# A change to a kernel

A Trainium2 kernel in Tile for eight cores. Each change is traced through the code before it is run; then its result is given, and at the end why.

## The inputs

From the reference program:

~~~python
D_MODEL = 1024
BATCH = 1
SEQ = 1024
DEPTH = 2
CHUNK = 64
N_META = 16
EPS = 1e-6
GLA_HEADS = 4
GLA_DV = D_MODEL // 2 // GLA_HEADS
GLA_DK = GLA_DV // 2
GLA_LOWRANK = 16
GLA_TAU = 16.0
FOX_DH = 64
FOX_HEADS = D_MODEL // 2 // FOX_DH
Q_BLOCK = 128
FORGET_BIAS_INIT = 4.0
D_FF = 128 * (-(-8 * D_MODEL // (3 * 128)))
CONV_W = 3
GLA_WIDTH = GLA_HEADS * GLA_DV
FOX_WIDTH = FOX_HEADS * FOX_DH
MIX_WIDTH = GLA_WIDTH + FOX_WIDTH
IN_SIZES = (GLA_HEADS * GLA_DK, GLA_HEADS * GLA_DK, GLA_WIDTH, GLA_WIDTH, GLA_LOWRANK,
            FOX_WIDTH, FOX_WIDTH, FOX_WIDTH, FOX_HEADS)
N_IN = sum(IN_SIZES)
kernel_name = "hymba_style_gla_fox_convffn_streaming"
_drawn_inputs = setup_float32
def setup_float32(seed: int = 0) -> dict:
    key = jax.random.key(0)
    ks = jax.random.split(key, 16)
    def nrm(k, shape, scale):
        return jax.random.normal(k, shape, jnp.float32) * scale
    return {
        'x': nrm(ks[0], (BATCH, SEQ, D_MODEL), 1.0),
        'meta_tokens': nrm(ks[1], (N_META, D_MODEL), 1.0),
        'attn_norm': 1.0 + nrm(ks[2], (DEPTH, D_MODEL), 0.02),
        'w_in': nrm(ks[3], (DEPTH, D_MODEL, N_IN), D_MODEL ** -0.5),
        'w_alpha_up': nrm(ks[4], (DEPTH, GLA_LOWRANK, GLA_HEADS * GLA_DK), GLA_LOWRANK ** -0.5),
        'b_alpha': nrm(ks[5], (DEPTH, GLA_HEADS * GLA_DK), 0.1),
        'b_forget': FORGET_BIAS_INIT + nrm(ks[6], (DEPTH, FOX_HEADS), 0.5),
        'gla_norm': 1.0 + nrm(ks[7], (DEPTH, GLA_WIDTH), 0.02),
        'fox_norm': 1.0 + nrm(ks[8], (DEPTH, FOX_WIDTH), 0.02),
        'w_out': nrm(ks[9], (DEPTH, MIX_WIDTH, D_MODEL), MIX_WIDTH ** -0.5),
        'ffn_norm': 1.0 + nrm(ks[10], (DEPTH, D_MODEL), 0.02),
        'w_up': nrm(ks[11], (DEPTH, D_MODEL, 2 * D_FF), D_MODEL ** -0.5),
        'conv_w': nrm(ks[12], (DEPTH, CONV_W, 2 * D_FF), CONV_W ** -0.5),
        'conv_b': nrm(ks[13], (DEPTH, 2 * D_FF), 0.02),
        'w_down': nrm(ks[14], (DEPTH, D_FF, D_MODEL), D_FF ** -0.5),
        'final_norm': 1.0 + nrm(ks[15], (D_MODEL,), 0.02),
    }
def setup_float32(seed=0):
    import zlib
    import numpy as np
    out = dict(_drawn_inputs(seed))
    spreads = {}
    factors = {'gla_norm': 5.837,
     'fox_norm': 3.224,
     'ffn_norm': 3.241,
     'conv_b': 3.03,
     'final_norm': 2.872}
    for name, (base, spread) in spreads.items():
        noise = np.random.default_rng([zlib.crc32(name.encode()), seed]).standard_normal(out[name].shape)
        drawn = base * np.exp(spread * noise) if base else spread * noise
        out[name] = __import__('jax').numpy.asarray(drawn.astype(out[name].dtype))
    for name, factor in factors.items():
        out[name] = (out[name] * factor).astype(out[name].dtype)
    return out
def setup_inputs():
    return {k: jnp.asarray(v).astype(jnp.bfloat16) for k, v in setup_float32(0).items()}
~~~

## The kernel

This version passes the check below. Parts that the changes do not touch are left out, as marked.

~~~python
import numpy as np
import ml_dtypes
import concourse.bass as bass
import concourse.tile as tile
from concourse import mybir
from concourse.kernels.custom_comms.operand import get_peer_info
from concourse.libnrt import PhysicalAddress, logical_to_physical_core_id
F32 = mybir.dt.float32
BF = mybir.dt.bfloat16
ACT = mybir.ActivationFunctionType
ALU = mybir.AluOpType
AX = mybir.AxisListType
D = 1024
FF = 2816
EPS = 1e-6
NEG = -1e30
META, HALO, OWN, T = 0, 16, 20, 148
GQ, GK, GV, GR, GL, FQ, FK, FV, FG = 0, 256, 512, 1024, 1536, 1552, 2064, 2576, 3088
RING = 22
def input_shard_spec():
    return {"fox_norm": (None, ("core_a", "core_b", "hbm"))}
def _consts():
# ... lines 23 to 35 left out
    c[66, 896:1024] = -1.0
    return c.astype(ml_dtypes.bfloat16)
def _consts32():
    c = np.zeros((8, 128, 328), np.float32)
    for r in range(8):
# ... lines 41 to 53 left out
        c[r, :, 312:328] = k2
    return c
def _turns():
    c = np.zeros((8, 128, 236), np.float32)
    for r in range(8):
        turn = (np.arange(22) + 2 * (11 * r // 8)) % 22
        for at, n, groups in ((0, 126, (16, 38, 104)), (126, 110, range(0, 110, 22))):
            src = np.arange(n)
            for g in groups:
                src[g:g + 22] = g + turn
            c[r, src, at + np.arange(n)] = 1
    return c.astype(ml_dtypes.bfloat16)
class K:
    pass
def kernel(tc, ins, outs):
    nc = tc.nc
    V, S, P, PE = nc.vector, nc.scalar, nc.gpsimd, nc.tensor
    out = outs[0]
    pid = nc.sync.partition_id()
    LNEXP, SILU = "natural_log_exp_and_others", "silu_and_others"
    def after(inst, on, why):
        tc.add_manual_dep(getattr(inst, "ins", inst), getattr(on, "ins", on).name,
                          mybir.DependencyInfo(mybir.DependencyClass.Sync, mybir.DependencyReason.DATA), reason=why)
# ... lines 77 to 82 left out
    with ExitStack() as es:
        cst = es.enter_context(tc.sbuf_pool(name="cst", bufs=1))
        wp = es.enter_context(tc.sbuf_pool(name="wp", bufs=RING))
        rot = es.enter_context(tc.sbuf_pool(name="rot", bufs=3))
        ps = es.enter_context(tc.psum_pool(name="ps", bufs=3))
        psv = es.enter_context(tc.psum_pool(name="psv", bufs=2))
        pacc = es.enter_context(tc.psum_pool(name="pacc", bufs=1))
        def pt(shape, dt=F32):
            return ps.tile(shape, dt, tag="ps", name="ps")
        def pd(shape, dt=F32):
            return psv.tile(shape, dt, tag="psv", name="psv")
        def warm(n, bank=None, src=None):
            bank = pt([128, 512]) if bank is None else bank
            src = cb if src is None else src
            for _ in range(n):
                PE.matmul(bank[:, 0:384], src[:, 0:128], src[:, 0:384], start=True, stop=True)
        def ring():
            return wp.tile([128, 2048], BF, tag="w", name="w")
# ... lines 101 to 103 left out
        def queued(d):
            if len(loads) >= 3:
                after(d, loads[-3], "loads in flight")
            if holds:
                after(d, holds.pop(), "the exchange first")
            loads.append(d)
        def wload_in(i, name, c0):
            t = ring()
            w = t[:].rearrange("p (k c) -> p k c", k=8)
            d = nc.sync.dma_start(out=w, in_=ins[name][i, :, bass.ds(c0, 256)].rearrange("(k p) c -> p k c", p=128))
            queued(d)
            return w
        def wload_rows(i, name, r0):
            t = ring()
            w = t[:].rearrange("p (k c) -> p k c", k=2)
            queued(nc.sync.dma_start(out=w, in_=ins[name][i, bass.ds(r0, 256), :].rearrange("(k p) c -> p k c", p=128)))
            return w
        cb = cst.tile([128, 1152], BF, name="cb")
        xo = ring()[:, 0:1024]
        xm = ring()[0:20, 0:1024]
        rows = [cst.tile([128, 128], BF, tag=f"rows{j}", name="rows") for j in range(4)]
        c32 = cst.tile([128, 328], F32, name="c32t")
        wsm = cst.tile([128, 16, 24], BF, name="wsm")
        wa = cst.tile([16, 2, 256], BF, name="wa")
        bfo = cst.tile([128, 16], BF, name="bfo")
        fg = cst.tile([64, 2], BF, name="fg")
        fgf = cst.tile([64, 2], F32, name="fgf")
        vt = cst.tile([128, 396], F32, name="vt")
        turns = cst.tile([128, 236], BF, name="turns")
# ... lines 133 to 137 left out
        nc.scalar.dma_start(out=xm[0:16, :], in_=ins["meta_tokens"][:, :])
        def vrows(eng, j, at, src, n):
            eng.dma_start(out=rows[j][at:at + n, :], in_=src)
        def vec2(name):
            return ins[name].rearrange("i (b p) -> (i b) p", p=128)
        vrows(nc.scalar, 0, 0, vec2("attn_norm"), 16)
        nc.scalar.dma_start(out=wsm[:, 0:8, 0:16], in_=ins["w_in"][0, :, GL:GL + 16].rearrange("(k p) c -> p k c", p=128))
# ... lines 145 to 165 left out
        h = cst.tile([128, 8, T], F32, name="h")
        xn = cst.tile([128, 8, T], BF, name="xn")
        va = cst.tile([128, 9, 128], BF, name="va")
        pm = cst.tile([128, 528], BF, name="pm")
        mt = cst.tile([128, 8, 9], F32, name="mt")
        nmm = cst.tile([128, 1], BF, name="nmm")
        zt = cst.tile([128, 312], F32, name="zt")
        yg = cst.tile([128, 4, T], BF, name="yg")
        ee = cst.tile([128, 2, T], F32, name="ee")
        epsb = cst.tile([128, 1], F32, name="epsb")
        s1 = cst.tile([67, 8, 3, T], BF, name="s1")
        s2 = cst.tile([64, 8, T], BF, name="s2")
        ytok = cst.tile([128, 1024], BF, name="ytok")
        finrow = cst.tile([128, 1024], BF, name="finrow")
        V.memset(pm[:], 0.0)
        V.memset(epsb[:], EPS)
        V.memset(s1[64:67, :, 0:2, :], 0.0)
        V.memset(nmm[:], 0.0)
        dummy = cst.tile([1, 2], F32, name="dummy")
# ... lines 185 to 197 left out
        P.tensor_scalar(out=s1[64:67, :, 0, :], in0=s1[64:67, :, 0, :], scalar1=0.0, scalar2=c32[64:67, 13:14], op0=ALU.mult, op1=ALU.add)
        P.memset(mt[:], NEG)
        P.tensor_copy(out=fgf[:], in_=fg[:])
        P.memset(va[:, :, 64:128], 1.0)
        P.memset(va[:, 8, 0:64], 0.0)
        def columns(parts):
            p = pd([128, 396])
            runs = []
            for j, a, z, c in parts:
                by = turns[0:126, 0:126] if j == 1 else turns[0:110, 126:236] if j == 2 else cb[a:z, a:z]
                PE.matmul(p[:, c:c + z - a], rows[j][a:z, :], by, start=True, stop=True)
                if runs and runs[-1][1] == c:
                    runs[-1][1] = c + z - a
                else:
                    runs.append([c, c + z - a])
            for c, z in runs:
                V.tensor_copy(out=vt[:, c:z], in_=p[:, c:z])
        def cwcol(i, j, b):
            c = (i * 3 + j) * 44 + b
            c = 158 + c if c < 110 else 136 + c - 110 if c < 132 else 268 + c - 132 if c < 260 else 28 + c - 260
            return vt[:, c:c + 1]
        vec = []
        for i in range(2):
# ... lines 221 to 226 left out
        bufs = []
        for i in range(2):
            b = K()
            b.flat = cst.tile([128, 4096], BF, tag=f"r1_{i}", name="r1")
# ... lines 231 to 233 left out
            b.g = cst.tile([128, 8, 130], F32, tag=f"g_{i}", name="g")
            b.r2 = cst.tile([128, 8, T], BF, tag=f"r2_{i}", name="r2")
            bufs.append(b)
        warm(19, src=pm)
        xh = [xo, xm]
        sq0 = rot.tile([128, 8, T], BF, tag="sq", name="sq", bufs=1)[:].rearrange("p a b -> p (a b)")
        ss0 = cst.tile([128, 8], F32, name="ss0")
        dia = cst.tile([128, 4, 128], BF, name="dia")
        V.memset(ss0[:], 1.0)
        for j, n in ((0, 128), (1, 20)):
            S.activation(out=sq0[0:n, 0:512], in_=xh[j][0:n, 0:512], func=ACT.Square, accum_out=ss0[0:n, 2 * j:2 * j + 1])
            V.tensor_tensor_reduce(out=sq0[0:n, 512:1024], in0=xh[j][0:n, 512:1024], in1=xh[j][0:n, 512:1024], scale=1.0, scalar=0.0,
                                   op0=ALU.mult, op1=ALU.add, accum_out=ss0[0:n, 2 * j + 1:2 * j + 2])
        V.tensor_tensor(out=ss0[:, 4:6], in0=ss0[:, 0:4:2], in1=ss0[:, 1:4:2], op=ALU.add)
        act(out=ss0[:, 6:8], in_=ss0[:, 4:6], func=ACT.Ln, scale=1.0 / 1024, bias=epsb[:, 0:1])
        act(out=ss0[:, 6:8], in_=ss0[:, 6:8], func=ACT.Exp, scale=-0.5)
        columns([(0, 0, 16, 0)])
        warm(3, src=pm)
        for j, n in ((0, 128), (1, 20)):
            V.tensor_scalar(out=dia[0:n, 2 * j, 0:n], in0=ident[0:n, 0:n], scalar1=ss0[0:n, 6 + j:7 + j], scalar2=None, op0=ALU.mult)
# ... lines 254 to 256 left out
        px = [pt([128, 2, 128]), pd([128, 2, 128])] + [pacc.tile([128, 512], F32, tag=f"acc{a}", name="acc")[:, 0:256].rearrange("p (a b) -> p a b", a=2)
                                                       for a in range(2)]
        pm20 = pd([128, 8, 20])
        for k in range(8):
            for z in range(2):
# ... lines 262 to 266 left out
        hal = cst.tile([128, 8, 4], F32, name="hal")
        V.tensor_tensor(out=xn[:, :, META:HALO], in0=pm20[:, :, 0:16], in1=gb0.to_broadcast([128, 8, 16]), op=ALU.mult)
        V.tensor_scalar(out=hal[:], in0=pm20[:, :, 16:20], scalar1=m1, scalar2=None, op0=ALU.mult)
        V.scalar_tensor_tensor(out=hal[:], in0=pm20[:, :, 12:16], scalar=m0, in1=hal[:], op0=ALU.mult, op1=ALU.add)
        V.tensor_tensor(out=xn[:, :, HALO:OWN], in0=hal[:], in1=gb0.to_broadcast([128, 8, 4]), op=ALU.mult)
# ... lines 272 to 275 left out
        def residual_in():
            pr, pm_ = pt([128, 8, 128], BF), pd([128, 8, 20], BF)
            for k in range(8):
                PE.transpose(pr[:, k, :], xo[:, k * 128:(k + 1) * 128], ident)
            for k in range(8):
                PE.transpose(pm_[:, k, :], xm[:, k * 128:(k + 1) * 128], cb[0:20, 0:20])
            V.tensor_copy(out=h[:, :, META:HALO], in_=pm_[:, :, 0:16])
            V.tensor_scalar(out=h[:, :, HALO:OWN], in0=pm_[:, :, 16:20], scalar1=m1, scalar2=None, op0=ALU.mult)
            V.scalar_tensor_tensor(out=h[:, :, HALO:OWN], in0=h[:, :, HALO - 4:HALO], scalar=m0,
                                   in1=h[:, :, HALO:OWN], op0=ALU.mult, op1=ALU.add)
            S.activation(out=h[:, :, OWN:T], in_=pr[:], func=ACT.Copy)
        ORDER = (3, 0, 4, 5, 1, 6, 7, 2)
        def rms(gain, c0=0, c1=T, between=None):
            n = c1 - c0
            sq = rot.tile([128, 8, T], BF, tag="sq", name="sq", bufs=1)
            hg = rot.tile([128, 4, T], F32, tag="sg", name="sg", bufs=1)
            for a, b in ((0, 3), (3, 6), (6, 8)):
                S.activation(out=sq[:, a:b, c0:c1], in_=h[:, a:b, c0:c1], func=ACT.Square)
            for k in range(3):
                P.tensor_scalar(out=hg[:, k, 0:n], in0=h[:, k, c0:c1], scalar1=gain[:, k:k + 1], scalar2=None, op0=ALU.mult)
            warm(7)
            pv = pt([128, T])
            for k in range(8):
                PE.matmul(pv[:, 0:n], o1024, sq[:, k, c0:c1], start=k == 0, stop=k == 7)
            warm(5) if between is None else between()
            rs = rot.tile([128, T], F32, tag="rs", name="rs", bufs=2)
            act(out=rs[:, 0:n], in_=pv[:, 0:n], func=ACT.Ln, bias=epsb[:, 0:1])
            act(out=rs[:, 0:n], in_=rs[:, 0:n], func=ACT.Exp, scale=-0.5)
            for k in ORDER:
                if k < 3:
                    P.tensor_tensor(out=xn[:, k, c0:c1], in0=hg[:, k, 0:n], in1=rs[:, 0:n], op=ALU.mult)
                else:
                    V.scalar_tensor_tensor(out=xn[:, k, c0:c1], in0=h[:, k, c0:c1], scalar=gain[:, k:k + 1],
                                           in1=rs[:, 0:n], op0=ALU.mult, op1=ALU.mult)
        def proj(w, bi, pool=pt):
            p = pool([128, T])
            for k in range(8):
                PE.matmul(p[:], w[:, k, bi * 128:(bi + 1) * 128], xn[:, k, :], start=k == 0, stop=k == 7)
            return p
        def layer(i, cc):
            v, b = vec[i], bufs[i]
            last = i == 1
            if i == 1:
                rms(v.attn)
            wk, wq_, wv_ = (wk_first if i == 0 and c0 == FK else [wload_in(i, "w_in", c0 + half * 256) for half in range(2)]
                            for c0 in (FK, FQ, FV))
            wgk = wload_in(i, "w_in", GK)
            wgv = [wload_in(i, "w_in", GV)]
            wgv.append(wload_in(i, "w_in", GV + 256))
            if i == 1:
                wgq = wload_in(i, "w_in", GQ)
                wr = [wload_in(i, "w_in", GR + half * 256) for half in range(2)]
            pl, pb0, pb1 = pt([128, T]), pt([128, T]), pd([128, T])
            for z, k in enumerate(ORDER if i == 1 else range(8)):
                PE.matmul(pb0[:], wk[0][:, k, 0:128], xn[:, k, :], start=z == 0, stop=z == 7)
# ... lines 331 to 333 left out
            glr = rot.tile([16, T], BF, tag="glr", name="glr", bufs=1)
            ez = rot.tile([128, 312], F32, tag="ez", name="ez", bufs=1)
            ls = rot.tile([128, 312], F32, tag="ls", name="ls", bufs=1)
            nlf = rot.tile([128, 16], BF, tag="nlf", name="nlf", bufs=1)
            bc = rot.tile([128, 2, T], F32, tag="bc", name="bc", bufs=1)
            ex = rot.tile([128, 2, T], F32, tag="ex", name="ex", bufs=1)
            dec = rot.tile([128, 2, 2], F32, tag="dec", name="dec", bufs=1)
            bend = bc[:, :, OWN:T].rearrange("p a (c t) -> p a c t", c=2)[:, :, :, 63]
            def logsig(c0, c1):
                S.activation(out=ez[:, c0:c1], in_=zt[:, c0:c1], func=ACT.Abs)
                act(out=ez[:, c0:c1], in_=ez[:, c0:c1], func=ACT.Exp, scale=-1.0)
                act(out=ez[:, c0:c1], in_=ez[:, c0:c1], func=ACT.Ln, bias=1.0)
                V.scalar_tensor_tensor(out=ls[:, c0:c1], in0=zt[:, c0:c1], scalar=0.0, in1=ez[:, c0:c1], op0=ALU.min, op1=ALU.subtract)
            def forget():
                pf = pd([128, 16])
                for k in range(8):
                    PE.matmul(pf[:, 0:8], xn[:, k, OWN:T], v.wsm[:, k, 16:24], start=k == 0, stop=k == 7)
                for k in range(8):
                    PE.matmul(pf[:, 8:16], xn[:, k, 0:128], v.wsm[:, k, 16:24], start=k == 0, stop=k == 7)
                V.tensor_tensor(out=zt[:, 2 * T:].rearrange("p (a b) -> p a b", a=2), in0=pf[:].rearrange("p (a b) -> p a b", a=2),
                                in1=v.bfo.unsqueeze(1).to_broadcast([128, 2, 8]), op=ALU.add)
            def forget_done():
                logsig(2 * T, 2 * T + 16)
                V.tensor_scalar(out=nlf[:], in0=ls[:, 2 * T:2 * T + 16], scalar1=-1.0, scalar2=None, op0=ALU.mult)
            def alpha():
                pa = pd([128, 2, T])
                for bb in range(2):
                    PE.matmul(pa[:, bb, :], v.wa[:, bb * 128:(bb + 1) * 128], glr[:], start=True, stop=True)
                for bb in range(2):
                    V.tensor_scalar(out=zt[:, bb * T:(bb + 1) * T], in0=pa[:, bb, :], scalar1=v.ba[:, bb:bb + 1], scalar2=None, op0=ALU.add)
            def crows(src, tri, n, c1, e0, nh):
                pc = pt([128, nh, n])
                for e in range(nh):
                    PE.matmul(pc[:, e, :], src[:, e0 + e:e0 + e + 1].to_broadcast([128, 128]), tri, start=True, stop=True)
                hi = rot.tile([67, 512], BF, tag="chi", name="chi", bufs=2)
                hv = hi[64:67, 0:nh * n].rearrange("p (a b) -> p a b", a=nh)
                S.activation(out=hv, in_=pc[64:67, :, :], func=ACT.Identity, scale=c32[64:67, 10:11], bias=c32[64:67, 11:12])
                V.scalar_tensor_tensor(out=s1[64:67, e0:e0 + nh, 1, c1:c1 + n], in0=pc[64:67, :, :], scalar=c32[64:67, 12:13],
                                       in1=hv, op0=ALU.mult, op1=ALU.add)
            c2 = 2 * T
            def logs(step):
                if step == 0:
                    S.activation(out=ez[:, 0:c2], in_=zt[:, 0:c2], func=ACT.Abs)
                    act(out=ez[:, 0:c2], in_=ez[:, 0:c2], func=ACT.Exp, scale=-1.0)
                else:
                    act(out=ez[:, 0:c2], in_=ez[:, 0:c2], func=ACT.Ln, bias=1.0)
            def decays(step=0):
                if step == 0:
                    V.scalar_tensor_tensor(out=ls[:, 0:c2], in0=zt[:, 0:c2], scalar=0.0, in1=ez[:, 0:c2], op0=ALU.min, op1=ALU.subtract)
                    scan()
                else:
                    chunk_ends()
            def scan():
                V.tensor_tensor_scan(out=bc[:].rearrange("p a b -> p (a b)"), data0=keep, data1=ls[:, 0:2 * T], initial=0.0,
                                     op0=ALU.mult, op1=ALU.add)
            def chunk_ends():
                if i == 0:
                    V.memset(ee[:, :, HALO:OWN], 0.0)
                for bb in range(2):
                    ch = bc[:, bb, OWN:T].rearrange("p (c t) -> p c t", c=2)
                    V.tensor_tensor(out=ee[:, bb, OWN:T].rearrange("p (c t) -> p c t", c=2),
                                    in0=ch[:, :, 63:64].to_broadcast([128, 2, 64]), in1=ch, op=ALU.subtract)
                V.tensor_tensor(out=ee[:, :, 0:16], in0=bc[:, :, 15:16].to_broadcast([128, 2, 16]), in1=bc[:, :, 0:16], op=ALU.subtract)
                act(out=ex[:], in_=ee[:], func=ACT.Exp, scale=1.0 / 16)
                act(out=dec[:], in_=bend, func=ACT.Exp, scale=1.0 / 16)
            c2 = 2 * T
            def low():
                S.activation(out=glr[:], in_=pl[0:16, :], func=ACT.Copy)
                if i == 0:
                    columns([(0, 0, 28, 0)])
# ... lines 404 to 408 left out
            for t, ws in ((1, wk), (0, wq_), (2, wv_)):
                for half in range(2):
                    for bi in range(2):
                        p = (pb0, pb1)[ne] if ne < 2 else proj(ws[half], bi, (pt, pd)[ne % 2])
                        for e in range(2):
                            d = half * 4 + bi * 2 + e
# ... lines 415 to 425 left out
            if i == 0:
                wgq = wload_in(i, "w_in", GQ)
                wr = [wload_in(i, "w_in", GR + half * 256) for half in range(2)]
            kp = rot.tile([128, 2, T], BF, tag="kp", name="kp", bufs=1)
            gv = rot.tile([128, 4, T], BF, tag="gv", name="gv", bufs=1)
            def gk_block(bb):
                p = proj(wgk, bb, pd)
                V.tensor_tensor(out=kp[:, bb, :], in0=p[:], in1=ex[:, bb, :], op=ALU.mult)
            def gv_block(hd):
                p = proj(wgv[hd // 2], hd % 2)
                S.activation(out=gv[:, hd, :], in_=p[:], func=ACT.Copy)
            gv_block(0)
            gv_block(1)
# ... lines 439 to 442 left out
            kv = rot.tile([128, 6, 128], BF, tag="kv", name="kv", bufs=1)
            kvm = rot.tile([16, 6, 128], BF, tag="kvm", name="kvm", bufs=1)
            gq = rot.tile([128, 2, T], BF, tag="gq", name="gq", bufs=1)
            sg = rot.tile([128, 4, T], F32, tag="sg", name="sg", bufs=1)
            gc = rot.tile([128, 4, T], F32, tag="gc", name="gc", bufs=1)
            u = rot.tile([128, 3, 2, 128], F32, tag="u", name="u", bufs=1)
            def turn_kv():
                pk = pt([128, 6, 128], BF)
                pkm = pt([128, 6, 128], BF)
                for j in range(6):
                    src = kp[:, j, :] if j < 2 else gv[:, j - 2, :]
                    PE.transpose(pk[:, j, :], src[:, OWN:T], ident)
                for j in range(6):
                    src = kp[:, j, :] if j < 2 else gv[:, j - 2, :]
                    PE.transpose(pkm[:, j, :], src[:, 0:128], ident)
                S.activation(out=kv[:], in_=pk[:], func=ACT.Copy)
                S.activation(out=kvm[:], in_=pkm[0:16], func=ACT.Copy)
            def gq_block(bb):
                p = proj(wgq, bb)
                S.activation(out=gq[:, bb, :], in_=p[:], func=ACT.Copy, scale=0.125)
            def gr_block(hd, now=True):
                p = proj(wr[hd // 2], hd % 2, pd)
                def take():
                    V.tensor_copy(out=gc[:, hd, :], in_=p[:])
                return take() if now else take
            def updates():
                pu = pt([128, 4, 128]), idle[:, 0:256].rearrange("p (a b) -> p a b", a=2)
                for j in (0, 2, 1):
                    for hd in range(4):
                        bb, q = hd // 2, (hd % 2) * 64
                        src = kvm[0:16] if j == 2 else kv[j * 64:(j + 1) * 64]
                        dst = pu[1][q:q + 64, bb, :] if j == 1 else pu[0][q:q + 64, j + bb, :]
                        PE.matmul(dst, src[:, bb, q:q + 64], src[:, 2 + hd, :], start=True, stop=True)
                S.activation(out=u[:, 0:2].rearrange("p a b c -> p (a b) c"), in_=pu[0][:], func=ACT.Copy)
                S.activation(out=u[:, 2], in_=pu[1], func=ACT.Copy)
            def send_updates():
                gs = rot.tile([128, 130], F32, tag="gs", name="gs", bufs=2)
                for bb in range(2):
                    V.scalar_tensor_tensor(out=gs[:, bb * 64:(bb + 1) * 64].bitcast(BF), in0=u[:, 0, bb, :], scalar=dec[:, bb, 1:2],
                                           in1=u[:, 2, bb, :], op0=ALU.mult, op1=ALU.add)
                V.tensor_tensor(out=gs[:, 128:130], in0=bend[:, :, 0], in1=bend[:, :, 1], op=ALU.add)
                inc = cc.remote_dma_broadcast_einops(b.g[:], gs[:], remote_sem=cc.sems[i * 3 + 1], repeat="R p c -> S p R c")
                cc.wait_inc(cc.sems[i * 3 + 1], inc, acquire=[b.g[:]])
                gates.append(P.memset(dummy[:, i:i + 1], 0.0))
            r1 = b.all
            km = r1[:, 0, 1, 0:16]
            GRP = ((0, 3), (3, 6), (6, 8))
            tot = rot.tile([128, 9], F32, tag="tot", name="tot", bufs=1)
            offs = rot.tile([128, 9], F32, tag="offs", name="offs", bufs=1)
            nms = {}
            def offsets():
                po = pd([128, 9])
                PE.matmul(po[:, 0:1], sel[:, :], r1[:, 0, 1, 15:16], start=True, stop=True)
                PE.matmul(po[:, 1:9], sel[:, :], r1[:, :, 1, T - 1], start=True, stop=True)
                V.tensor_copy(out=tot[:], in_=po[:])
                V.tensor_tensor_scan(out=offs[:], data0=tot[:], data1=tot[:], initial=0.0, op0=ALU.add, op1=ALU.bypass)
            def metamax():
                pmt = pd([128, 9, 16])
                for q in range(8):
                    PE.matmul(pmt[:, q, :], r1[:, q, 0, OWN:T], km, start=True, stop=True)
                PE.matmul(pmt[:, 8, :], r1[:, 0, 0, 0:128], km, start=True, stop=False)
                PE.matmul(pmt[:, 8, :], ident, mqk[:, 0:16], start=False, stop=True)
                V.tensor_reduce(out=mt[:, :, 8:9], in_=pmt[:, 0:8, :], axis=AX.X, op=ALU.max)
                V.tensor_reduce(out=nmm[0:16, :], in_=pmt[0:16, 8, :], axis=AX.X, op=ALU.max, negate=True)
            def rowmax(q, starts=(0, 4)):
                lq = r1[:, q, 0, OWN:T]
                for j0 in starts:
                    if j0 > q:
                        break
                    j1 = min(j0 + 4, q + 1)
                    p = pd([128, 4, 128])
                    jd = j1 - 1 if j1 == q + 1 else j1
                    if jd > j0:
                        PE.matmul(p[:, 0:jd - j0, :], lq, r1[:, j0:jd, 1, OWN:T], start=True, stop=True)
                    if jd < j1:
                        PE.matmul(p[:, jd - j0, :], lq, r1[:, q, 1, OWN:T], start=True, stop=False)
                        PE.matmul(p[:, jd - j0, :], ident, mqk, start=False, stop=True)
                    V.tensor_reduce(out=mt[:, q, j0:j1].unsqueeze(2), in_=p[:, 0:j1 - j0, :], axis=AX.X, op=ALU.max)
            def groupmax(g):
                q0, q1 = GRP[g]
                nq = q1 - q0
                V.tensor_tensor(out=mt[:, q0:q1, 0:8], in0=mt[:, q0:q1, 0:8],
                                in1=offs[:, 0:8].unsqueeze(1).to_broadcast([128, nq, 8]), op=ALU.add)
                nms[g] = rot.tile([128, 4], BF, tag="nm", name="nm", bufs=2)
                V.tensor_reduce(out=nms[g][:, 0:nq].unsqueeze(2), in_=mt[:, q0:q1, :], axis=AX.X, op=ALU.max, negate=True)
            def maxrows(g):
                q0, q1 = GRP[g]
                pr = pt([128, 4, 128])
                for q in range(q1 - q0):
                    PE.matmul(pr[:, q, :], nms[g][:, q:q + 1].to_broadcast([128, 128]), ident, start=True, stop=True)
                if g == 0:
                    PE.matmul(pr[:, 3, 0:16], nmm[:, 0:1].to_broadcast([128, 128]), cb[:, 0:16], start=True, stop=True)
                S.activation(out=r1[64:65, q0:q1, 0, OWN:T], in_=pr[64:65, 0:q1 - q0], func=ACT.Copy)
                if g == 0:
                    S.activation(out=r1[64:65, 0, 0, 0:16], in_=pr[64:65, 3, 0:16], func=ACT.Copy)
            def attend(g, pv):
                q0, q1 = GRP[g]
                nq = q1 - q0
                n = nq * 128
                todo = []
                def pv_step():
                    lhs, a, rhs, j = todo.pop(0)
                    PE.matmul(pv[:, a * 128:n], lhs, rhs, start=j < 0, stop=j == q1 - 1)
                for j in range(-1, q1):
                    a = max(0, j - q0)
                    p = pt([128, 4, 128])
                    pf_ = p[:].rearrange("p a b -> p (a b)")
                    lk = r1[:, 0, 1, 0:128] if j < 0 else r1[:, j, 1, OWN:T]
                    if j >= q0:
                        PE.matmul(p[:, a, :], lk, r1[:, j, 0, OWN:T], start=True, stop=False)
                        PE.matmul(p[:, a, :], ident, mkq, start=False, stop=True)
                        if a + 1 < nq:
                            PE.matmul(p[:, a + 1:nq, :], lk, r1[:, j + 1:q1, 0, OWN:T], start=True, stop=True)
                    else:
                        PE.matmul(p[:, 0:nq], lk, r1[:, q0:q1, 0, OWN:T], start=True, stop=True)
                    if j < 0:
                        m = n
                        if g == 0:
                            m = n + 16
                            PE.matmul(p[:, 3, 0:16], lk, r1[:, 0, 0, 0:16], start=True, stop=False)
                            PE.matmul(p[:, 3, 0:16], ident, mkq[:, 0:16], start=False, stop=True)
                        act(out=pm[0:16, 0:m], in_=pf_[0:16, 0:m], func=ACT.Exp)
                        if g == 0:
                            PE.matmul(pv[:, n:m], va[:, 8, :], pm[:, n:m], start=True, stop=True)
                        todo.append((va[:, 8, :], 0, pm[:, 0:n], j))
                    else:
                        e = rot.tile([128, 384], BF, tag="pe", name="pe", bufs=4)
                        act(out=e[:, a * 128:n], in_=pf_[:, a * 128:n], func=ACT.Exp, bias=offs[:, j:j + 1])
                        todo.append((va[:, j, :], a, e[:, a * 128:n], j))
                    if len(todo) > 2:
                        pv_step()
                    yield
                while todo:
                    pv_step()
                yield
            def vacc(a):
                return pacc.tile([128, 512], F32, tag=f"acc{a}", name="acc")
            sqs, frs = {}, {}
            def fsquare(g, pv, n):
                sqs[g] = rot.tile([128, 400], BF, tag="fsq", name="fsq", bufs=2)
                if g == 2:
                    S.activation(out=sqs[g][:, 0:n], in_=pv[:, 0:n], func=ACT.Square)
                else:
                    tmp = rot.tile([128, 400], BF, tag="ftm", name="ftm", bufs=1)
                    V.tensor_copy(out=tmp[:, 0:n], in_=pv[:, 0:n])
                    V.tensor_tensor(out=sqs[g][:, 0:n], in0=tmp[:, 0:n], in1=tmp[:, 0:n], op=ALU.mult)
            def frstd(g, n):
                pn = pt([128, 512])
                PE.matmul(pn[:, 0:n], wnorm, sqs[g][:, 0:n], start=True, stop=True)
                frs[g] = rot.tile([64, 400], F32, tag="fr", name="fr", bufs=2)
                act(out=frs[g][:, 0:n], in_=pn[0:64, 0:n], func=ACT.Ln)
                act(out=frs[g][:, 0:n], in_=frs[g][:, 0:n], func=ACT.Exp, scale=-0.5)
            def fscale(g, pv):
                q0, q1 = GRP[g]
                n = (q1 - q0) * 128
                V.scalar_tensor_tensor(out=s2[:, q0:q1, OWN:T], in0=pv[0:64, 0:n].rearrange("p (a b) -> p a b", b=128), scalar=v.fox,
                                       in1=frs[g][:, 0:n].rearrange("p (a b) -> p a b", b=128), op0=ALU.mult, op1=ALU.mult)
                q1 = min(q1, 7)
                V.tensor_copy(out=s2[:, q0 + 1:q1 + 1, HALO:OWN], in_=s2[:, q0:q1, T - 4:T])
                if g == 0:
                    V.scalar_tensor_tensor(out=s2[:, 0, 0:16], in0=pv[0:64, n:n + 16], scalar=v.fox, in1=frs[g][:, n:n + 16],
                                           op0=ALU.mult, op1=ALU.mult)
                    V.tensor_copy(out=s2[:, 1:8, 0:16], in_=s2[:, 0:1, 0:16].to_broadcast([64, 7, 16]))
                    V.tensor_copy(out=s2[:, 0, HALO:OWN], in_=s2[:, 0, HALO - 4:HALO])
            su = rot.tile([128, 9, 2, 128], BF, tag="su", name="su", bufs=1)
            wl = rot.tile([128, 2, 9], F32, tag="wl", name="wl", bufs=1)
            G = b.g
            def prefix_weights():
                ld = G[:, :, 128:130].rearrange("p s b -> p b s")
                lm = rot.tile([128, 2, 8], F32, tag="lm", name="lm", bufs=1)
                V.tensor_tensor(out=lm[:], in0=ld, in1=mlt.unsqueeze(1).to_broadcast([128, 2, 8]), op=ALU.mult)
                cs = rot.tile([128, 2, 8], F32, tag="cs", name="cs", bufs=1)
                V.tensor_tensor_scan(out=cs[:].rearrange("p a b -> p (a b)"), data0=keep8, data1=lm[:].rearrange("p a b -> p (a b)"),
                                     initial=0.0, op0=ALU.mult, op1=ALU.add)
                V.tensor_tensor(out=wl[:, :, 0:8], in0=cs[:, :, 7:8].to_broadcast([128, 2, 8]), in1=cs[:], op=ALU.subtract)
                V.tensor_copy(out=wl[:, :, 8:9], in_=cs[:, :, 7:8])
                act(out=wl[:], in_=wl[:], func=ACT.Exp, scale=1.0 / 16)
            def prefix_terms():
                V.tensor_tensor(out=wl[:, :, 0:8], in0=wl[:, :, 0:8], in1=mlt.unsqueeze(1).to_broadcast([128, 2, 8]), op=ALU.mult)
                gu = G[:, :, 0:128].bitcast(BF).rearrange("p s (b v) -> p s b v", b=2)
                wu_ = wl[:, :, 0:8].rearrange("p b s -> p s b").unsqueeze(3)
                for eng, s0, s1_ in ((P, 5, 8), (V, 0, 5)):
                    eng.tensor_tensor(out=su[:, s0:s1_], in0=gu[:, s0:s1_], in1=wu_[:, s0:s1_].to_broadcast([128, s1_ - s0, 2, 128]), op=ALU.mult)
                P.tensor_tensor(out=su[:, 8], in0=u[:, 1], in1=wl[:, :, 8:9].to_broadcast([128, 2, 128]), op=ALU.mult)
            st = [rot.tile([128, 2, 128], BF, tag=f"st{j}", name="st", bufs=1) for j in range(4)]
            def prefix_sum():
                p0 = pd([128, 2, 128])
                for s in range(9):
                    PE.matmul(p0[:].rearrange("p a b -> p (a b)"), ident, su[:, s].rearrange("p a b -> p (a b)"), start=s == 0, stop=s == 8)
                return p0
            def states(p0):
                for bb in range(2):
                    V.scalar_tensor_tensor(out=st[1][:, bb, :], in0=p0[:, bb, :], scalar=dec[:, bb, 0:1], in1=u[:, 0, bb, :],
                                           op0=ALU.mult, op1=ALU.add)
                for bb in range(2):
                    V.scalar_tensor_tensor(out=st[2][:, bb, :], in0=st[1][:, bb, :], scalar=dec[:, bb, 1:2], in1=u[:, 2, bb, :],
                                           op0=ALU.mult, op1=ALU.add)
                V.tensor_copy(out=st[0][:], in_=p0[:])
            obs = []
            def outputs():
                for par in range(2):
                    q = par * 64
                    po = pd([128, 2, T])
                    for bb in range(2):
                        for j, (a, z) in ((0, (16, 20)), (1, (20, 84)), (2, (84, 148)), (3, (0, 16))):
                            PE.matmul(po[:, bb, a:z], st[j][q:q + 64, bb, :], gq[q:q + 64, bb, a:z], start=True, stop=True)
                    ob = rot.tile([128, 2, T], BF, tag="gob", name="gob", bufs=2)
                    V.tensor_copy(out=ob[:], in_=po[:])
                    sq = rot.tile([128, 2, T], BF, tag="gsq", name="gsq", bufs=2)
                    V.tensor_tensor(out=sq[:], in0=ob[:], in1=ob[:], op=ALU.mult)
                    obs.append((ob, sq))
            def out_norms():
                pns, ogs, grs = [], [], []
                for ob, sq in obs:
                    pn = pt([128, 2, T])
                    PE.matmul(pn[:].rearrange("p a b -> p (a b)"), o128, sq[:].rearrange("p a b -> p (a b)"), start=True, stop=True)
                    pns.append(pn)
                for par in range(2):
                    gr = rot.tile([128, 2, T], F32, tag="grs", name="grs", bufs=2)
                    act(out=gr[:], in_=pns[par][:], func=ACT.Ln, bias=epsb[:, 0:1])
                    grs.append(gr)
                for par in range(2):
                    og = rot.tile([128, 2, T], F32, tag="og", name="og", bufs=2)
                    for bb in range(2):
                        hd = bb * 2 + par
                        V.scalar_tensor_tensor(out=og[:, bb, :], in0=obs[par][0][:, bb, :], scalar=v.gla[:, hd:hd + 1], in1=gc[:, hd, :],
                                               op0=ALU.mult, op1=ALU.mult)
                    ogs.append(og)
                sig(1, 0)
                sig(1, 1)
                for par in range(2):
                    gr = grs[par]
                    V.scalar_tensor_tensor(out=gr[:], in0=gr[:], scalar=0.5, in1=sg[:, par::2, :], op0=ALU.mult, op1=ALU.add)
                    act(out=gr[:], in_=gr[:], func=ACT.Exp, scale=-1.0)
                V.tensor_copy(out=b.r2[64:128, 0::2, :], in_=b.r2[0:64, 1::2, :])
                for par in range(2):
                    V.tensor_tensor(out=yg[:, par::2, :], in0=ogs[par][:], in1=grs[par][:], op=ALU.mult)
            def sig(j, step):
                g_, o = gc[:, 2 * j:2 * j + 2], sg[:, 2 * j:2 * j + 2]
                if step == 0:
                    act(out=o, in_=g_, func=ACT.Exp, scale=-1.0)
                else:
                    act(out=o, in_=o, func=ACT.Ln, bias=1.0)
            pv0, pv1, idle = vacc(0), vacc(1), vacc(2)
            a0, a1 = attend(0, pv0), attend(1, pv1)
            turn_kv()
            offsets()
# ... lines 690 to 692 left out
            groupmax(0)
            pvt = pt([128, 9, 64], BF)
            for r in range(8):
                PE.transpose(pvt[:, r, :], r1[0:64, r, 2, OWN:T], cb[0:64, 0:64])
            PE.transpose(pvt[:, 8, :], r1[0:64, 0, 2, 0:128], cb[0:64, 0:64])
            S.activation(out=va[:, 0:8, 0:64], in_=pvt[:, 0:8, :], func=ACT.Copy)
            S.activation(out=va[0:16, 8, 0:64], in_=pvt[0:16, 8, :], func=ACT.Copy)
            rowmax(3)
            maxrows(0)
# ... lines 702 to 730 left out
            gq_block(1)
            next(a1)
            pv2 = vacc(2)
            a2 = attend(2, pv2)
            next(a2)
            V.tensor_copy(out=st[3][:], in_=u[:, 1])
            fscale(0, pv0)
            next(a2)
            fsquare(1, pv1, 384)
            next(a2)
            prefix_terms()
            gr_block(0)
            next(a2)
            gr_block(1)
            next(a2)
            frstd(1, 384)
            next(a2)
            next(a2)
            p0 = prefix_sum()
            next(a2)
            fscale(1, pv1)
            next(a2)
            states(p0)
            next(a2)
            fsquare(2, pv2, 256)
            outputs()
            sig(0, 0)
            frstd(2, 256)
            late = [gr_block(2, False), gr_block(3, False)]
            fscale(2, pv2)
            inc = cc.remote_dma_broadcast_einops(b.r2[0:64], s2[:], remote_sem=cc.sems[i * 3 + 2], rearrange="R p S c -> S p R c")
            cc.wait_inc(cc.sems[i * 3 + 2], inc, acquire=[b.r2[:]])
            gates.append(P.memset(dummy[:, i:i + 1], 0.0))
            sig(0, 1)
            for f in late:
                f()
            out_norms()
            if i == 0:
                residual_in()
                columns([(0, 0, 32, 0), (1, 0, 126, 32), (2, 0, 110, 158), (3, 0, 128, 268)])
            warm(12 if last else 6)
            c0, c1 = (HALO + 2, T) if last else (0, T)
            n = c1 - c0
            wo = [wload_rows(i, "w_out", r * 256) for r in range(4)]
            def accs():
                return [pacc.tile([128, 512], F32, tag=f"acc{a}", name="acc")[:, 0:3 * T].rearrange("p (a b) -> p a b", a=3) for a in range(3)]
            def residual(acc, z=0):
                for a in range(3):
                    k1 = min(3, 8 - a * 3)
                    V.tensor_tensor(out=h[:, a * 3:a * 3 + k1, c0 + z:c1], in0=h[:, a * 3:a * 3 + k1, c0 + z:c1],
                                    in1=acc[a][:, 0:k1, z:n], op=ALU.add)
            acc = accs()
            for kb in range(4):
                for ob in range(8):
                    PE.matmul(acc[ob // 3][:, ob % 3, 0:n], wo[2 + kb // 2][:, kb % 2, ob * 128:(ob + 1) * 128], b.r2[:, kb * 2, c0:c1],
                              start=kb == 0 and ob % 3 == 0, stop=False)
            for a in range(3):
                for kb in (0, 2, 1, 3):
                    for ob in range(a * 3, min(a * 3 + 3, 8)):
                        PE.matmul(acc[a][:, ob % 3, 0:n], wo[kb // 2][:, kb % 2, ob * 128:(ob + 1) * 128], yg[:, kb, c0:c1],
                                  start=False, stop=kb == 3 and ob in (2, 5, 7))
            residual(acc)
            def resid_hi():
                warm(8)
                V.tensor_copy(out=hi, in_=h[:, :, OWN:T])
                for k in range(8):
                    PE.matmul(acc[k // 4][:, (k % 4) * 128:(k % 4 + 1) * 128], hi[:, k, :], ident, start=k % 4 == 0, stop=False)
            def resid_lo():
                for k in range(8):
                    PE.matmul(acc[k // 4][:, (k % 4) * 128:(k % 4 + 1) * 128], lo[:, k, :], ident, start=False, stop=False)
            if last:
                hl = bufs[0].g[:].rearrange("p a b -> p (a b)").bitcast(BF)[:, 0:2048].rearrange("p (z a b) -> p z a b", z=2, a=8)
                hi, lo = hl[:, 0], hl[:, 1]
                acc = [pacc.tile([128, 512], F32, tag=f"acc{a}", name="acc") for a in range(2)]
# ... lines 805 to 810 left out
            pend = []
            pmeta = pd([128, 8, 16])
            def cols(kb):
                return 16 if not last and kb > 3 else 0
            def send_meta():
                part = rot.tile([128, 130], F32, tag="gs", name="gs", bufs=2)
                V.tensor_copy(out=part[:, 0:128], in_=pmeta[:].rearrange("p a b -> p (a b)"))
                G = bufs[1].g
                V.memset(part[:, 128:130], 0.0)
                inc = cc.remote_dma_broadcast_einops(G[:], part[:], remote_sem=cc.sems[10], repeat="R p c -> S p R c")
                cc.wait_inc(cc.sems[10], inc, acquire=[G[:]])
                for w in (4, 2, 1):
                    P.tensor_tensor(out=G[:, 0:w, 0:128], in0=G[:, 0:w, 0:128], in1=G[:, w:2 * w, 0:128], op=ALU.add)
                P.tensor_tensor(out=h[:, :, 0:16], in0=h[:, :, 0:16], in1=G[:, 0, 0:128].rearrange("p (a b) -> p a b", a=8), op=ALU.add)
            def down(kb, wd, bi, a_t, part=(0, 1)):
                if last:
                    for z in part:
                        PE.matmul(acc[z][:], a_t[:, 2:n], wd[:, bi, z * 512:(z + 1) * 512], start=False, stop=kb == 21)
                    return
                for ob in range(8):
                    PE.matmul(acc[ob // 3][:, ob % 3, 16:n], wd[:, bi, ob * 128:(ob + 1) * 128], a_t[:, 16:n],
                              start=kb == 0 and ob % 3 == 0, stop=kb == 21 and ob in (2, 5, 7))
                if kb < 4:
                    for ob in range(8):
                        PE.matmul(pmeta[:, ob, :], wd[:, bi, ob * 128:(ob + 1) * 128], a_t[:, 0:16],
                                  start=kb == 0 and ob == 0, stop=kb == 3 and ob == 7)
                if kb == 3:
                    send_meta()
            conv = []
            def glu(kb, wd, bi, ys, eng=V):
                gsl = rot.tile([128, T], F32, tag="gsl", name="gsl", bufs=2)
                z = cols(kb)
                act(out=gsl[:, z:n], in_=ys[1][:, z:n], func=ACT.Silu)
                at = rot.tile([128, T], BF, tag="at", name="at", bufs=5)
                eng.tensor_tensor(out=at[:, z:n], in0=ys[0][:, z:n], in1=gsl[:, z:n], op=ALU.mult)
                if not last and kb in (2, 3):
                    V.tensor_scalar(out=at[:, 0:16], in0=at[:, 0:16], scalar1=c32[:, 14:15], scalar2=None, op0=ALU.mult)
                pend.append((kb, wd, bi, at))
            for c in range(11):
# ... lines 850 to 855 left out
                if c == 0:
                    ups = [pt([128, 2, T]) for _ in range(2)]
                    for j, k in enumerate(ORDER):
                        for bi in range(2):
                            for z, w in enumerate((wu, wg)):
                                PE.matmul(ups[bi][:, z, 0:n], w[:, k, bi * 128:(bi + 1) * 128], xn[:, k, c0:c1],
                                          start=j == 0 and z == 0, stop=j == 7 and z == 1)
                for bi in range(2):
                    kb = c * 2 + bi
# ... lines 865 to 867 left out
                    else:
                        p = pt([128, 2, T])
                        for z, w in enumerate((wu, wg)):
                            for k in range(8):
                                PE.matmul(p[:, z, z0:n], w[:, k, bi * 128:(bi + 1) * 128], xn[:, k, c0 + z0:c1], start=k == 0, stop=k == 7)
                    if last and kb == 2:
                        resid_lo()
                    if len(pend) >= 2 and kb < 20:
                        down(*pend.pop(0))
                    ys = {}
                    for z in (1, 0):
                        fb = z * 22 + kb
                        y = rot.tile([128, T], F32, tag=f"y{z}", name="y", bufs=3)
                        S.activation(out=y[:, z0:n], in_=p[:, z, z0:n], func=ACT.Identity, scale=v.cw(2, fb), bias=v.cb[:, fb:fb + 1])
                        ys[z] = y
                    if kb == 21:
                        glu(*conv.pop(0), eng=P)
                    for tap in (1, 0):
                        for z in (1, 0):
# ... lines 887 to 890 left out
                    if len(conv) > 1:
                        glu(*conv.pop(0), eng=P if kb == 20 else V)
            glu(*conv.pop(0))
            S.preload_act_table_set(LNEXP)
            if last:
                for a in pend[:-1]:
                    down(*a)
                for z in range(2):
                    down(*pend[-1], part=(z,))
                return acc
            for a in pend:
                down(*a)
            residual(acc, 16)
        shared = [x for b in bufs for x in (b.flat[:], b.g[:], b.r2[:])]
        with tc.collective(replica_groups=[list(range(8))], shared_outs=shared, sems=11) as cc:
# ... lines 906 to 908 left out
            fsq = rot.tile([128, 8, T], BF, tag="sq", name="sq", bufs=1)
            ss = rot.tile([128, 4], F32, tag="ss", name="ss", bufs=1)
            for z in range(2):
                S.activation(out=fsq[:, z * 4:z * 4 + 4, 0:128], in_=acc[z][:].rearrange("p (a b) -> p a b", a=4),
                             func=ACT.Square, accum_out=ss[:, z:z + 1])
                if z == 0:
                    V.tensor_scalar(out=ss[:, 2:3], in0=ss[:, 0:1], scalar1=1.0 / 1024, scalar2=EPS, op0=ALU.mult, op1=ALU.add)
# ... lines 916 to 942 left out
~~~

## The check

Each version is built for the chip and then run in the instruction-level simulator with its race detector on. The run must end, and the outputs must be finite and agree with the reference within bounds. A version can fail by a data race, a semaphore race, a deadlock, NaN or inf, wrong values, a read of memory that it has not written, or a refusal by the build. The simulator fills memory that was never written with NaN and refuses most reads of bytes that still belong to an earlier tile. Tile gives a tile its slot at its first write; tiles of one tag take their slots in the order in which the code first writes them, while other ready work may be reordered; a deadlock over slots is found when the kernel is built. The race detector takes semaphore waits and drains, with what follows from them, as order. Queue order serves between TensorE's matmuls and transposes, except in the row-tile case below; on another engine it does not order a compute instruction's write after an earlier compute instruction's read, whatever the distance. It also counts as data races, when nothing orders them, two engines on one PSUM bank and 32-partition quadrant, reads included; two matmuls from different row tiles of one tiling mode into one bank and quadrant; and two Pool instructions in which different Q7 cores both read or both write the same 16 partitions, the cores being counted from each operand's start partition. A wait on an engine's compute instruction covers its earlier compute instructions. Most reads of SBUF or PSUM bytes last written under another tensor's name are refused, padding included.

## Change 1, to the kernel above

~~~diff
--- before.py
+++ after.py
@@ -461,7 +461,7 @@
                 p = proj(wgq, bb)
                 S.activation(out=gq[:, bb, :], in_=p[:], func=ACT.Copy, scale=0.125)
             def gr_block(hd, now=True):
-                p = proj(wr[hd // 2], hd % 2, pd)
+                p = proj(wr[hd // 2], hd % 2, pd if now else pt)
                 def take():
                     V.tensor_copy(out=gc[:, hd, :], in_=p[:])
                 return take() if now else take
@@ -542,6 +542,8 @@
                 todo = []
                 def pv_step():
                     lhs, a, rhs, j = todo.pop(0)
+                    if j < 0 and g == 0:
+                        PE.matmul(pv[:, n:n + 16], va[:, 8, :], pm[:, n:n + 16], start=True, stop=True)
                     PE.matmul(pv[:, a * 128:n], lhs, rhs, start=j < 0, stop=j == q1 - 1)
                 for j in range(-1, q1):
                     a = max(0, j - q0)
@@ -562,8 +564,6 @@
                             PE.matmul(p[:, 3, 0:16], lk, r1[:, 0, 0, 0:16], start=True, stop=False)
                             PE.matmul(p[:, 3, 0:16], ident, mkq[:, 0:16], start=False, stop=True)
                         act(out=pm[0:16, 0:m], in_=pf_[0:16, 0:m], func=ACT.Exp)
-                        if g == 0:
-                            PE.matmul(pv[:, n:m], va[:, 8, :], pm[:, n:m], start=True, stop=True)
                         todo.append((va[:, 8, :], 0, pm[:, 0:n], j))
                     else:
                         e = rot.tile([128, 384], BF, tag="pe", name="pe", bufs=4)
@@ -621,15 +621,13 @@
                 V.tensor_tensor(out=wl[:, :, 0:8], in0=wl[:, :, 0:8], in1=mlt.unsqueeze(1).to_broadcast([128, 2, 8]), op=ALU.mult)
                 gu = G[:, :, 0:128].bitcast(BF).rearrange("p s (b v) -> p s b v", b=2)
                 wu_ = wl[:, :, 0:8].rearrange("p b s -> p s b").unsqueeze(3)
-                for eng, s0, s1_ in ((P, 5, 8), (V, 0, 5)):
+                for eng, s0, s1_ in ((P, 6, 8), (V, 0, 6)):
                     eng.tensor_tensor(out=su[:, s0:s1_], in0=gu[:, s0:s1_], in1=wu_[:, s0:s1_].to_broadcast([128, s1_ - s0, 2, 128]), op=ALU.mult)
                 P.tensor_tensor(out=su[:, 8], in0=u[:, 1], in1=wl[:, :, 8:9].to_broadcast([128, 2, 128]), op=ALU.mult)
             st = [rot.tile([128, 2, 128], BF, tag=f"st{j}", name="st", bufs=1) for j in range(4)]
-            def prefix_sum():
-                p0 = pd([128, 2, 128])
-                for s in range(9):
+            def prefix_sum(p0, s0):
+                for s in range(s0, s0 + 3):
                     PE.matmul(p0[:].rearrange("p a b -> p (a b)"), ident, su[:, s].rearrange("p a b -> p (a b)"), start=s == 0, stop=s == 8)
-                return p0
             def states(p0):
                 for bb in range(2):
                     V.scalar_tensor_tensor(out=st[1][:, bb, :], in0=p0[:, bb, :], scalar=dec[:, bb, 0:1], in1=u[:, 0, bb, :],
@@ -649,7 +647,7 @@
                     ob = rot.tile([128, 2, T], BF, tag="gob", name="gob", bufs=2)
                     V.tensor_copy(out=ob[:], in_=po[:])
                     sq = rot.tile([128, 2, T], BF, tag="gsq", name="gsq", bufs=2)
-                    V.tensor_tensor(out=sq[:], in0=ob[:], in1=ob[:], op=ALU.mult)
+                    S.activation(out=sq[:], in_=po[:], func=ACT.Square)
                     obs.append((ob, sq))
             def out_norms():
                 pns, ogs, grs = [], [], []
@@ -746,18 +744,21 @@
             frstd(1, 384)
             next(a2)
             next(a2)
-            p0 = prefix_sum()
+            fscale(1, pv1)
+            p0 = pd([128, 2, 128])
+            prefix_sum(p0, 0)
             next(a2)
-            fscale(1, pv1)
+            prefix_sum(p0, 3)
             next(a2)
-            states(p0)
+            prefix_sum(p0, 6)
             next(a2)
             fsquare(2, pv2, 256)
-            outputs()
+            states(p0)
             sig(0, 0)
             frstd(2, 256)
             late = [gr_block(2, False), gr_block(3, False)]
             fscale(2, pv2)
+            outputs()
             inc = cc.remote_dma_broadcast_einops(b.r2[0:64], s2[:], remote_sem=cc.sems[i * 3 + 2], rearrange="R p S c -> S p R c")
             cc.wait_inc(cc.sems[i * 3 + 2], inc, acquire=[b.r2[:]])
             gates.append(P.memset(dummy[:, i:i + 1], 0.0))
~~~

### Trace

1. The hunks, in order.
 - `gr_block`: with `now=False` the projection takes tag `ps` (3 banks), not `psv` (2 banks).
 - `attend`: the g==0 matmul into `pv[:, n:n+16]` moves into `pv_step`, just before the j<0 step. It touches `pv0`, `va[:, 8]` and `pm`.
 - `prefix_terms`: the Pool/Vector split of `su` goes from 5 to 6.
 - `prefix_sum`: takes `p0` and `s0` and issues three matmuls per call.
 - `outputs`: `sq` becomes a ScalarE Square of PSUM `po`, not a Vector product of `ob`.
 - Call order: `fscale(1, pv1)` comes earlier, `prefix_sum` is split over three places, `states` follows `fsquare(2)`, and `outputs` follows `fscale(2)`.

2. Bank total: ps 3 + psv 2 + pacc tags acc0..acc2 at bufs=1 makes 8 banks, unchanged. No SBUF tile is added.

3. Do the late tiles starve tag `ps`? First writes in code order are the attend `p` tiles (each released by its Exp), `pn` of `frstd(2)`, late0, late1, then the two `pn` of `out_norms`.
 Call the slots A, B, C: `frstd(2)` in A, late0 in B, late1 in C. Between `late = [...]` and `for f in late: f()` stand `fscale(2)`, `outputs`, the send and `sig(0, 1)`. `outputs` allocates only `pd`, so nothing asks for a fourth `ps` slot.
 `out_norms` pn0 takes A after the Ln of `frstd(2)`, and pn1 takes B after `V.tensor_copy(out=gc[:, hd, :], in_=p[:])` of late0. That copy precedes every `out_norms` instruction in code and needs the projection. The two `act(... Ln ...)` calls then free both. No cycle.

4. Tag `psv`: gr_block(0) and gr_block(1) each occupy a slot until their immediate Vector copy. `p0` takes the next one and holds it over three prefix calls.
 From `p0 = pd(...)` to `states(p0)` there are `next(a2)` calls, which use `pt` and `pv2`, and `fsquare(2)`, which uses SBUF. No `pd` is asked for.
 `outputs` then takes po0 in the other slot and po1 in p0's slot, after `V.tensor_copy(out=st[0][:], in_=p0[:])`. That copy waits on the prefix matmuls. Closed.

5. Prefix loop by hand: s0=0 gives s=0,1,2 with start only at s=0. s0=3 gives 3,4,5 with neither flag. s0=6 gives 6,7,8 with stop at 8. All nine terms appear once.
 Can a start between the calls clear p0's bits? By the Trainium skill's PSUM page, a first matmul clears bits only over its own 2 KiB bank and written quadrants. The interleaved attend matmuls go to `ps` tiles and `pv2` in pacc, which are other banks. The partial sum survives.

6. `su` writers: Pool covers 6:8, Vector covers 0:6, and Pool covers 8. Every index 0..8 is written before its matmul. Both Pool instructions start at partition 0, so each Q7 core keeps its own 16 partitions. Vector's operands `gu` and `wu_` start at partition 0, so no quadrant mismatch arises. Shapes: `s1_ - s0` is 6 and 2, matching the slices.

7. Generator count for `a2`: j runs -1..7, which is 9 yields, plus one after the drain: 10. The calls are one after creation, one after `fscale(0)`, one after `fsquare(1)`, one each after gr_block(0) and gr_block(1), two around the `frstd(1)` pair, then one after each prefix call: 1+1+1+2+2+3 = 10. The tenth drains `todo`, so `fsquare(2, pv2, 256)` sees a finished sum. The generator is not exhausted, so no StopIteration.

8. The moved meta matmul: for g=0, n=384, so it writes columns 384:400 of a 512-column bank. `n` and `g` are in the closure.
 The first pop occurs when `len(todo) > 2`, on the trip j=1, and takes j=-1. It issues the `n:n+16` matmul with start, then `pv[:, 0:384]` with start. Later steps j=0..2 accumulate in 0:384 without start.
 Does the start at 384:400 damage an open sum? It runs before the first write to 0:384, so nothing is open. The next start clears bits but not data, and columns 384:400 keep their finished values.

9. Could `pm[:, 384:400]` be overwritten before the delayed read? `a1` writes `pm[0:16, 0:384]` and `a2` writes `pm[0:16, 0:256]`; neither reaches column 384. Partitions 16..127 hold zero from `V.memset(pm[:], 0.0)`. Columns 0:384 are read at the same code place as before. `va[:, 8]` is read later than before, so its writer comes no later relative to the read. The part of the schedule between `maxrows(0)` and `gq_block(1)` is left out, but the readers of pv0 column 384, `fsquare(0)` and `fscale(0)`, make sense only after a0's drain. The changed matmul lies inside that same generator, well before the drain.

10. `S.activation(out=sq[:], in_=po[:], func=ACT.Square)` beside `V.tensor_copy(out=ob[:], in_=po[:])`: two engines read one bank, and the Trainium skill's PSUM page counts ScalarE-read with VectorE-read as a collision. Does something order them? Both go through the same tile `po`, and Tile serializes a same-bank pair of two engines within a tensor, reads included. po0 and po1 lie in different banks, so overlap between those is legal.
 Operands: fp32 PSUM in, bf16 SBUF out, shape [128, 2, 148], legal for ScalarE. The slot of `po` is released only after both readers.

11. Coverage of `po`: column ranges (16,20), (20,84), (84,148), (0,16) cover all 148 for both bb, so Square reads no unwritten column. Each `po` uses a single q, so one bank sees a single row tile. Numerically, the square of the fp32 value replaces the square of the bf16-rounded one. Both round to bf16 on output, a small difference per element, averaged over 128 rows by `o128`.

12. Moved calls: `fscale(1, pv1)` reads `frs[1]`, assigned by `frstd(1, 384)` above it, and pv1, complete since `fsquare(1)`. `states` writes st[0..2] before `outputs`, while st[3] was copied after `next(a2)`. `outputs` needs gq, written by `gq_block`. `fsq` and `fr` have bufs=2: index 2 reuses the slot of index 0, last read in `fscale(0)` and `frstd(0)`, both earlier. The send still follows `fscale(2)`, so s2 is complete, and `obs` is filled before `out_norms`. The semaphore lines are unchanged.

13. Weighing: slot orders close with no cycle, the split accumulation keeps its flags and bank, and the delayed meta matmul keeps its order against the main start. The riskiest new access is the ScalarE read of `po` next to the Vector copy, closed by Tile's ordering of two engines on one tensor's bank. The forecast is that the version passes.

Verdict before the run: it passes the check (chance of passing: 90 in 100).

### Result

The version passed the check.

## Why change 1 passed

A near version deadlocked:

~~~text
concourse.bass_interp.DeadlockException: Deadlock detected!
Tile psv_987 (needed by I-988, InstMatmult from kernel.py::646) is waiting for a slot of tag 'psv' (without tag= or offset=, a tile's tag is its name) of pool 'psv' (bufs=2); all of that tag's slots are held by psv_967, psv_976.
Tile w_1619 (needed by I-1620, InstDMACopy from kernel.py::113) is waiting for a slot of tag 'w' (without tag= or offset=, a tile's tag is its name) of pool 'wp' (bufs=22); all of that tag's slots are held by w_1077, w_1079, w_1081, w_1083, w_118, w_119, w_1202, w_1204, w_1206, w_1262, w_1264, w_1266, w_1343, w_1345, w_1347, w_1440, w_1442, w_1444, w_1537, w_1539, w_1541, w_1617.
[cut]
~~~

From that version to this one:

~~~diff
--- before.py
+++ after.py
@@ -462,5 +462,5 @@
                 S.activation(out=gq[:, bb, :], in_=p[:], func=ACT.Copy, scale=0.125)
             def gr_block(hd, now=True):
-                p = proj(wr[hd // 2], hd % 2, pd)
+                p = proj(wr[hd // 2], hd % 2, pd if now else pt)
                 def take():
                     V.tensor_copy(out=gc[:, hd, :], in_=p[:])
~~~

The place most easily broken is the slot order of tag `psv`, which has two banks. The change moves `outputs()` below `late = [gr_block(2, False), gr_block(3, False)]`. Each late block holds its bank until `for f in late: f()`, and that loop stands after `outputs()`, which asks for `po = pd([128, 2, T])`. Tiles of one tag are first written in code order, so with both late projections in `psv` the first `po` needs a bank that only a later copy frees. That copy, `V.tensor_copy(out=gc[:, hd, :], in_=p[:])`, is never reached.

The line that prevents this is `p = proj(wr[hd // 2], hd % 2, pd if now else pt)`. The late pair takes two of the three `ps` banks, and `outputs()` takes no `ps` tile.

The near version differs only in keeping `pd` there. Its message says a matmul's `psv` tile waits while `psv_967, psv_976` hold both slots. By the line numbers of the hunk at 647, `kernel.py::646` is the matmul into `po` in `outputs`. The numbers fit the code order: eight matmuls follow each held tile, as in a projection, and the two Vector instructions of `fscale(2, pv2)` follow the second, so the held tiles are the two late projections and `psv_987` is the first `po`. The wait of `w_1619` likely follows from it: weight tiles are not released because the later work stalls.

Before the change, `outputs()` stood ahead of the late pair, so `psv` sufficed.

On a chip. No chip run of this version is shown, and a pass in the simulator leaves that open.

The trace in hindsight. The forecast was right. Step 3 decided it for the moved blocks: it found that `outputs` "allocates only `pd`" and that the late pair sits in `ps`. It tested `ps` for starvation, and step 4 covered `psv`, placing po0 and po1 without naming what the old pool would have done.

The generator count of 10 holds: yields for j from -1 to 7, then the drain.

Step 9 rested partly on left-out lines: its "make sense only after a0's drain" is a guess about where `fsquare(0)` stands. The pass settles that doubt for the checker, and also the doubt in step 10 about Square and the copy reading one `po`, and step 11's rounding.

To carry over. When a call that allocates from a PSUM tag is moved between tiles of that tag and their deferred releasing copies, count the tiles held at its first write against `bufs`, and check which tag the held tiles use.
